# A change to a kernel

A Trainium2 kernel in Tile for eight cores. Each change is traced through the code before it is run; then its result is given, and at the end why.

## The inputs

From the reference program:

~~~python
D_MODEL = 1024
BATCH = 1
SEQ = 512
DEPTH = 1
N_META = 16
RET_HEADS = 4
RET_QK_DIM = D_MODEL // RET_HEADS
RET_WIDTH = 2 * D_MODEL
RET_V_DIM = RET_WIDTH // RET_HEADS
RET_CHUNK = 64
GLA_HEADS = 4
GLA_K_DIM = (D_MODEL // 2) // GLA_HEADS
GLA_WIDTH = D_MODEL
GLA_V_DIM = GLA_WIDTH // GLA_HEADS
GLA_GATE_RANK = 16
GLA_GATE_TAU = 16.0
GLA_CHUNK = 16
ROPE_BASE = 10000.0
EPS = 1e-6
IN_SIZES = (RET_HEADS * RET_QK_DIM, RET_HEADS * RET_QK_DIM, RET_WIDTH, RET_WIDTH,
            GLA_HEADS * GLA_K_DIM, GLA_HEADS * GLA_K_DIM, GLA_WIDTH, GLA_WIDTH,
            GLA_GATE_RANK, D_MODEL, D_MODEL)
IN_COLS = sum(IN_SIZES)
kernel_name = "hybrid_retention_gla_gated_merge"
_drawn_inputs = setup_float32
def setup_float32(seed: int = 0) -> dict:
    key = jax.random.key(0)
    ks = jax.random.split(key, 12)
    f = jnp.float32
    gk_dim = GLA_HEADS * GLA_K_DIM
    return {
        "x": jax.random.normal(ks[0], (BATCH, SEQ, D_MODEL), f),
        "meta_tokens": jax.random.normal(ks[1], (N_META, D_MODEL), f),
        "norm_gain": 1.0 + 0.02 * jax.random.normal(ks[2], (DEPTH, D_MODEL), f),
        "w_in": jax.random.normal(ks[3], (DEPTH, D_MODEL, IN_COLS), f) * D_MODEL ** -0.5,
        "w_gate_up": jax.random.normal(ks[4], (DEPTH, GLA_GATE_RANK, gk_dim), f) * GLA_GATE_RANK ** -0.5,
        "b_gate": 0.01 * jax.random.normal(ks[5], (DEPTH, gk_dim), f),
        "ret_norm_gain": 1.0 + 0.02 * jax.random.normal(ks[6], (DEPTH, RET_WIDTH), f),
        "gla_norm_gain": 1.0 + 0.02 * jax.random.normal(ks[7], (DEPTH, GLA_WIDTH), f),
        "w_branch_ret": jax.random.normal(ks[8], (DEPTH, RET_WIDTH, D_MODEL), f) * RET_WIDTH ** -0.5,
        "w_branch_gla": jax.random.normal(ks[9], (DEPTH, GLA_WIDTH, D_MODEL), f) * GLA_WIDTH ** -0.5,
        "w_out": jax.random.normal(ks[10], (DEPTH, D_MODEL, D_MODEL), f) * D_MODEL ** -0.5,
        "final_norm_gain": 1.0 + 0.02 * jax.random.normal(ks[11], (D_MODEL,), f),
    }
def setup_float32(seed=0):
    import zlib
    import numpy as np
    out = dict(_drawn_inputs(seed))
    spreads = {}
    factors = {'norm_gain': 3.193,
     'b_gate': 29.745,
     'ret_norm_gain': 31.427,
     'gla_norm_gain': 32.69,
     'final_norm_gain': 7.984}
    for name, (base, spread) in spreads.items():
        noise = np.random.default_rng([zlib.crc32(name.encode()), seed]).standard_normal(out[name].shape)
        drawn = base * np.exp(spread * noise) if base else spread * noise
        out[name] = __import__('jax').numpy.asarray(drawn.astype(out[name].dtype))
    for name, factor in factors.items():
        out[name] = (out[name] * factor).astype(out[name].dtype)
    return out
def setup_inputs():
    return {k: jnp.asarray(v).astype(jnp.bfloat16) for k, v in setup_float32(0).items()}
~~~

## The kernel

This version passes the check below. Parts that the changes do not touch are left out, as marked.

~~~python
import numpy as np
from concourse import bass, mybir
from concourse.libnrt import PhysicalAddress, TRN2_NUM_CORES_PER_NODE, get_dma_mask_from_physical, logical_to_physical_core_id
from concourse.kernels.custom_comms.operand import DstId, remote_transfer
BF = mybir.dt.bfloat16
F32 = mybir.dt.float32
ACT = mybir.ActivationFunctionType
ALU = mybir.AluOpType
EPS = 1e-6
GROUPS = [list(range(8))]
XR = 128
RW = 512 - XR
SW = 1024
GW = 256 + XR
def input_shard_spec():
    return {}
def rope_tables():
    half = 128
# ... lines 19 to 22 left out
    dec = np.zeros((4, 128, 10), np.float32)
# ... lines 24 to 33 left out
def body(tc, ins, outs):
# ... lines 35 to 39 left out
    cs_d = nc.inline_tensor(cs_np.astype(ml_dtypes.bfloat16), name="rope_cs")
# ... lines 41 to 45 left out
    with tc.sbuf_pool(name="const", bufs=1) as const, tc.sbuf_pool(name="main", bufs=1) as main, \
            tc.sbuf_pool(name="w2", bufs=1) as w2p, tc.sbuf_pool(name="pre", bufs=1) as pre, \
            tc.sbuf_pool(name="s2", bufs=1) as S2, tc.psum_pool(name="p2a", bufs=1) as P2A:
        xt = main.tile([128, 5, 1024], BF, name="xt")
        gain8 = const.tile([8, 128], BF, name="gain8")
        quadm = const.tile([128, 128], F32, name="quadm")
        w1 = main.tile([128, 8, 512], BF, name="w1")
        def w_src(col, n, k0=0, k1=8):
            return w_in[0, 128 * k0:128 * k1, bass.ds(col, n)].rearrange("(k p) c -> p k c", p=128)
        warm = const.tile([128, 512], BF, name="warm")
        neghalf = const.tile([128, 5], F32, name="neghalf")
        ident = const.tile([128, 128], BF, name="ident")
        ones = const.tile([128, 1], F32, name="ones")
        ss = main.tile([128, 5], F32, name="ss")
        pa = P2A.tile([128, 512], F32, name="pa")
        def warmup(n, w=512):
            for _ in range(n):
                nc.tensor.matmul(pa[:, 0:w], warm[:, 0:128], warm[:, 0:w], start=True, stop=True)
        fr_w = const.tile([128, 1], F32, name="fr_w")
        nc.vector.memset(warm[:], 0.0)
        nc.vector.memset(neghalf[:], -0.5)
        nc.vector.memset(ones[:], 1.0)
        nc.vector.memset(ss[:], 1.0)
        nc.vector.memset(xt[0:32, 4, :], 0.0)
        nc.gpsimd.memset(ident[:], 1.0)
        nc.gpsimd.affine_select(ident[:], ident[:], pattern=[[1, 128]], compare_op=ALU.is_equal, fill=0.0, base=0, channel_multiplier=-1)
        warmup(17, 256)
        nc.sync.dma_start(out=xt[:, 0, :], in_=x[0, 0:128, :])
        nc.scalar.dma_start(out=xt[:, 1, :], in_=x[0, 128:256, :])
        nc.scalar.dma_start(out=gain8[:], in_=ins["norm_gain"][0, :].rearrange("(k p) -> k p", p=128))
        nc.scalar.activation(fr_w[:], neghalf[:, 0:1], ACT.Square)
        pid = nc.partition_id()
        col1 = nc.s_assert_within(pid * 512 + (pid // 4) * 5136 + 2048, 2048, 2048 + 7 * 512 + 5136)
        nc.sync.dma_start(out=w1[:, 0:4, :], in_=w_src(col1, 512, 0, 4))
        nc.sync.dma_start(out=w1[:, 4:8, :], in_=w_src(col1, 512, 4, 8))
        trim = const.tile([128, 128], BF, name="trim")
        gainT = const.tile([128, 8], F32, name="gainT")
# ... lines 83 to 86 left out
        hg = pid % 4
# ... lines 88 to 92 left out
        dec = const.tile([128, 10], F32, name="dec")
        hg = nc.s_assert_within(hg, 0, 3)
# ... lines 95 to 103 left out
        def U(k, c0=0, c1=512):
            return uTa[:, k, c0:c1] if k < KS else uTb[:, k - KS, c0:c1]
        def UM(k, n=32):
            return uMa[:, k, 0:n] if k < KS else uMb[:, k - KS, 0:n]
        stage = main.tile([128, 4, SW], BF, name="stage")
        recv = main.tile([64, 8, SW], BF, name="recv")
        allf = [main.tile([128, 8, 256], BF, name=f"allf{i}") for i in range(2)]
        w2 = main.tile([128, 8, max(RW, GW)], BF, name="w2")
        v5 = main.tile([128, 5, 512], BF, name="v5")
        S5 = main.tile([128, 5, 512], BF, name="S5")
        G4 = xt[:, 0:4, 0:512]
        hgain = main.tile([128, 512], BF, name="hgain")
        wr = w2p.tile([128, 16, 1024], BF, name="wr")
        wg2 = w2p.tile([128, 8, 1024], BF, name="wg2")
        wo = w2p.tile([128, 8, 1024], BF, name="wo")
        xres = [main.tile([128, 256], BF, name=f"xres{i}") for i in range(2)]
        fgain = main.tile([128, 256], BF, name="fgain")
        R = main.tile([128, 5], F32, name="R")
        R2 = main.tile([128, 5], F32, name="R2")
        Rh = main.tile([128, 5], F32, name="Rh")
        Rs = main.tile([128, 4], F32, name="Rs")
        Rd = main.tile([128, 4], F32, name="Rd")
        nRd = main.tile([128, 1], F32, name="nRd")
        Rd2 = main.tile([128, 4], F32, name="Rd2")
# ... lines 128 to 130 left out
                pta = P.tile([128, KS, 128], BF, name="ps")
                ptb = P.tile([128, 8 - KS, 128], BF, name="ps")
            else:
                pt = P2A.tile([128, 8, 32], BF, name="pt0")
# ... lines 135 to 141 left out
        def sumsq(t):
            n = 128 if t < 4 else 32
            if t in (0, 2):
                sq = pre.tile([128, 1024], BF, name="sqd")
                nc.vector.tensor_tensor_reduce(sq[:n], xt[:n, t, :], xt[:n, t, :], 1.0 / 1024, 0.0, ALU.mult, ALU.add, ss[:n, t:t + 1])
            else:
                sq = pre.tile([128, 1024], BF, name="sqa")
                nc.scalar.activation(sq[:n], xt[:n, t, :], ACT.Square, scale=1.0 / 32, accum_out=ss[:n, t:t + 1])
        def rstd_a(a, b):
            nc.vector.tensor_scalar(R[:, a:b], ss[:, a:b], EPS, None, ALU.add)
            nc.gpsimd.tensor_tensor(R[:, a:b], R[:, a:b], neghalf[:, a:b], ALU.pow)
        def rstd_b(a, b):
            nc.vector.tensor_tensor(R2[:, a:b], R[:, a:b], R[:, a:b], ALU.mult)
        def load_k(dst, name, q):
            nc.sync.dma_start(out=dst[:, 4 * q:4 * q + 4, :], in_=ins[name][0, 512 * q:512 * q + 512, :].rearrange("(k p) c -> p k c", p=128))
        def load_phase2():
            nc.sync.dma_start(out=fgain[:], in_=ins["final_norm_gain"][:].rearrange("(g f) -> g f", g=4).unsqueeze(1).to_broadcast([4, 32, 256]))
            for X in range(2):
                for cg in range(4):
                    src = x[0, 256 * X:256 * X + 256, 256 * cg:256 * cg + 256].rearrange("(l c) f -> c l f", c=8)[bass.ds(pid, 1)]
                    nc.sync.dma_start(out=xres[X][32 * cg:32 * cg + 32, :], in_=src.rearrange("o l f -> (o l) f"))
            load_k(wg2, "w_branch_gla", 0)
            load_k(wg2, "w_branch_gla", 1)
            for q in range(3):
                load_k(wr, "w_branch_ret", q)
        def load_wo(q):
            nc.sync.dma_start(out=wo[:, 2 * q:2 * q + 2, :], in_=ins["w_out"][0, 256 * q:256 * q + 256, :].rearrange("(k p) c -> p k c", p=128))
        def proj512(P, ts, w, mid=None):
            pss = [P.tile([128, 512], F32, name="ps") for t in ts]
            for hf in range(2):
                for i, (ps, t) in enumerate(zip(pss, ts)):
                    for k in range(4 * hf, 4 * hf + 4):
                        nc.tensor.matmul(ps[:], U(k, 128 * t, 128 * t + 128), w[:, k, :], start=k == 0, stop=k == 7, skip_group_check=True)
                if hf == 0 and mid is not None:
                    mid()
            return pss
        def proj_first(P, w, early):
            pss = [P.tile([128, 512], F32, name="ps") for t in range(2)]
# ... lines 180 to 199 left out
        def ret_g(P, B, t):
            ps = P.tile([128, 512], F32, name="ps")
            for k in range(8):
                nc.tensor.matmul(ps[:, 0:RW], U(k, 128 * t, 128 * t + 128), w2[:, k, 0:RW], start=k == 0, stop=k == 7)
            sg = B.tile([128, RW], BF, name="sg")
            nc.scalar.activation(sg[:], ps[:, 0:RW], ACT.Silu, scale=R[:, t:t + 1])
            (nc.vector if t < 3 else nc.gpsimd).tensor_tensor(G4[:, t, 0:RW], sg[:], hgain[:, 0:RW], ALU.mult)
        def av_mm(P, t):
            ps = P.tile([128, 512], F32, name="ps")
# ... lines 209 to 221 left out
        def ret_av(P, B, t):
            ps = av_mm(P, t)
            mv, rs = av_stat(B, t, ps)
            av_out(B, t, ps, mv, rs)
        def av_out(B, t, ps, mv, rs):
            on = B.tile([128, 512], BF, name="on")
# ... lines 228 to 249 left out
            ps = P.tile([128, 512], F32, name="ps")
# ... lines 251 to 263 left out
        def gla_av(P, B, t):
# ... lines 265 to 271 left out
            ps = P.tile([128, 512], F32, name="ps")
# ... lines 273 to 276 left out
            nc.scalar.activation(junk[:], ps[:, 0:256], ACT.Square, scale=Rs[:, t:t + 1], accum_out=so[:])
            og = B.tile([128, 256], BF, name="og")
            nc.vector.tensor_scalar(so[:], so[:], EPS, None, ALU.add)
            nc.gpsimd.tensor_tensor(so[:], so[:], neghalf[:, 0:1], ALU.pow)
            nc.vector.tensor_tensor(og[:], ps[:, 0:256], G4[:, t, 0:256], ALU.mult)
            nc.vector.tensor_scalar(stage[:, t, 0:256], og[:], so[:], R[:, t:t + 1], ALU.mult, ALU.mult)
        def meta_v(ps, w, n):
            for kk in range(2):
                for j in range(4):
                    nc.tensor.matmul(ps[32 * j:32 * j + 32, 0:n], UM(2 * j + kk), w[:, 2 * j + kk, 0:n],
                                     start=kk == 0, stop=kk == 1, skip_group_check=True)
        with tc.collective(replica_groups=GROUPS, shared_outs=[recv[:], allf[0][:], allf[1][:]], sems=4) as cc:
            def a2a(t, c0, c1):
                cc.remote_dma_broadcast_einops(recv[16 * t:16 * t + 16, :, c0:c1], stage[:, t, c0:c1],
                                               remote_sem=cc.sems[t // 2], rearrange="R (r S) f -> S r R f")
            def a2a_early(t):
                a2a(t, 512, 1024)
            def a2a_late(t):
# ... lines 295 to 412 stand in the diff
                        wgk = A.tile([128, 8, 128], BF, name="wgk")
                        nc.sync.dma_start(out=wgk[:], in_=w_src(6656 + g * 128, 128))
                        wgq = A.tile([128, 8, 128], BF, name="wgq")
                        nc.sync.dma_start(out=wgq[:], in_=w_src(6144 + g * 128, 128))
                        wgv = A.tile([128, 8, 256], BF, name="wgv")
                        nc.sync.dma_start(out=wgv[:], in_=w_src(7168 + g * 256, 256))
                        nc.sync.dma_start(out=w2[:, :, 0:256], in_=w_src(8192 + g * 256, 256))
# ... lines 420 to 426 stand in the diff
                        psS = pa[:].rearrange("p (a b) -> p a b", a=4)
                        pv = proj_first(P, w1, True)
                        nc.vector.tensor_scalar(Rh[:, 0:2], R[:, 0:2], 0.5, None, ALU.mult)
                        rstd_b(0, 5)
                        tms = []
                        for t in range(2):
                            tm = B.tile([128, 512], BF, name="tm")
                            nc.scalar.activation(tm[:], pv[t][:], ACT.Tanh, scale=Rh[:, t:t + 1])
                            tms.append(tm)
                        nc.vector.tensor_scalar(nbg[:], bg16[:], -1.0, None, ALU.mult)
                        nc.vector.tensor_scalar(Rh[:, 2:4], R[:, 2:4], 0.5, None, ALU.mult)
                        nc.vector.tensor_scalar(Rs[:], R[:, 0:4], 1.0 / 16, None, ALU.mult)
                        dumm = A.tile([128, 1], F32, name="dumm")
                        nc.scalar.activation(dumm[:], neghalf[:, 0:1], ACT.Softplus)
                        pl = P.tile([128, 5, 16], F32, name="ps")
                        for t in range(5):
                            for k in range(8):
                                lhs = U(k, 128 * t, 128 * t + 128) if t < 4 else UM(k)
                                n = 128 if t < 4 else 32
                                nc.tensor.matmul(pl[0:n, t, :], lhs, wlr[:, k, :], start=k == 0, stop=k == 7, skip_group_check=True)
                        gln = A.tile([128, 5, 16], BF, name="gln")
                        nc.vector.tensor_tensor(gln[:, 0:4, :], pl[:, 0:4, :], R[:, 0:4].unsqueeze(2).to_broadcast([128, 4, 16]), ALU.mult)
# ... lines 449 to 451 left out
                        pk = P.tile([128, 512], F32, name="ps")
                        for k in range(8):
                            nc.tensor.matmul(pk[:], wgk[:, k, :], U(k), start=k == 0, stop=k == 7)
                        pgl = P.tile([16, 544], BF, name="ps")
# ... lines 456 to 460 left out
                        pm = P2A.tile([128, 32], F32, name="pt0")
# ... lines 462 to 464 left out
                        pq = P.tile([128, 512], F32, name="ps")
# ... lines 466 to 477 left out
                        psz = P.tile([128, 512], F32, name="ps")
                        nc.tensor.matmul(psz[:], wup[:], glrT[:, 16:528], start=True, stop=True)
                        pm = P2A.tile([128, 32], F32, name="pt0")
# ... lines 481 to 542 left out
                            ps = P.tile([128, 512], F32, name="ps")
# ... lines 544 to 569 left out
                        pg = [gla_gp(P, 0), gla_gp(P, 1)]
# ... lines 571 to 580 left out
                        ps = P.tile([128, 512], F32, name="ps")
                        nc.tensor.matmul(ps[:], kmr[:].rearrange("p a b -> p (a b)"), qm[:], start=True, stop=True)
                        nc.scalar.copy(Sm, ps[:])
                        ps = P.tile([128, 512], F32, name="ps")
# ... lines 585 to 587 left out
                        ps = P.tile([128, 512], F32, name="ps")
                        for m in range(2):
                            nc.tensor.matmul(ps[:, 256 * m:256 * m + 256], kl[512][:, 128 * m:128 * m + 128], ql[512][:, 256:512], start=True, stop=True, skip_group_check=True)
                        gla_ge(B, 0, pg[0])
                        gla_ge(B, 1, pg[1])
                        nc.vector.tensor_copy(S5[:, 2, :], ps[:])
                        gla_av(P, B, 0)
                        gla_av(P, B, 1)
                        gla_me(B, 2, pm2[0])
                        a2a_late(0)
                        a2a_late(1)
                        nc.gpsimd.memset(wr[0:1, 12, 0:1], 0.0)
                        load_k(wr, "w_branch_ret", 3)
                        a2a_early(2)
                        gla_m(P, B, (3,))
                        a2a_early(3)
                        gla_ge(B, 2, gla_gp(P, 2))
                        gla_av(P, B, 2)
                        a2a_late(2)
# ... lines 607 to 757 stand in the diff
~~~

## The check

Each version is built for the chip and then run in the instruction-level simulator with its race detector on. The run must end, and the outputs must be finite and agree with the reference within bounds. A version can fail by a data race, a semaphore race, a deadlock, NaN or inf, wrong values, a read of memory that it has not written, or a refusal by the build. The simulator fills memory that was never written with NaN and refuses most reads of bytes that still belong to an earlier tile. Tile gives a tile its slot at its first write; tiles of one tag take their slots in the order in which the code first writes them, while other ready work may be reordered; a deadlock over slots is found when the kernel is built.

## Change 1, to the kernel above

~~~diff
--- before.py
+++ after.py
@@ -295,118 +295,165 @@
                 a2a(t, 0, 512)
             def a2a_wait(X):
                 cc.wait_inc(cc.sems[X], 64, acquire=[recv[32 * X:32 * X + 32]])
-            with tc.sbuf_pool(name="ph1", bufs=2) as B, tc.psum_pool(name="p1", bufs=6) as P:
-                def prologue():
-                    pgn = P.tile([128, 8], BF, name="ps")
-                    nc.tensor.transpose(pgn[:], gain8[:], ident[0:8, 0:8])
-                    nc.vector.tensor_copy(gainT[:], pgn[:])
-                    xpose(P, 0)
-                    warmup(2)
-                    xpose(P, 1)
-                    warmup(2)
-                    sumsq(0)
-                    sumsq(1)
-                    nc.gpsimd.memset(trim[:], 1.0)
-                    nc.gpsimd.affine_select(trim[:], trim[:], pattern=[[1, 128]], compare_op=ALU.is_ge, fill=0.0, base=0, channel_multiplier=-1)
-                with tc.If(pid < 4) as cmp:
-                    h = nc.s_assert_within(pid, 0, 3)
-                    with tc.sbuf_pool(name="ra", bufs=1) as A:
-                        wk = A.tile([128, 8, 256], BF, name="wk")
-                        nc.sync.dma_start(out=wk[:], in_=w_src(1024 + h * 256, 256))
-                        wq = A.tile([128, 8, 256], BF, name="wq")
-                        nc.sync.dma_start(out=wq[:], in_=w_src(h * 256, 256))
-                        tk = A.tile([128, 2, 528], BF, name="tk")
-                        nc.sync.dma_start(out=tk[:], in_=cs_d[:, :, :])
-                        nc.sync.dma_start(out=w2[:, :, 0:256], in_=w_src(4096 + h * 512, 256))
-                        nc.sync.dma_start(out=w2[:, :, 256:RW], in_=w_src(4096 + h * 512 + 256, RW - 256))
-                        nc.sync.dma_start(out=hgain[:], in_=ins["ret_norm_gain"][0:1, bass.ds(h * 512, 512)].to_broadcast([128, 512]))
-                        load_phase2()
-                        prologue()
-                        kTm = A.tile([128, 2, 4, 32], BF, name="kTm")
-                        nc.gpsimd.memset(kTm[:], 0.0)
-                        vs = A.tile([128, 5], F32, name="vs")
-                        pv = proj_first(P, w1, False)
-                        rstd_b(0, 2)
-                        nc.vector.tensor_tensor(vs[:, 0:2], R2[:, 0:2], dec[:, 5:7], ALU.mult)
-                        nc.vector.tensor_scalar(v5[:, 0, :], pv[0][:], vs[:, 0:1], None, ALU.mult)
-                        nc.scalar.mul(v5[:, 1, :], pv[1][:], vs[:, 1:2])
-                        rstd_a(2, 5)
-                        rstd_b(2, 5)
-                        nc.vector.tensor_tensor(vs[:, 2:4], R2[:, 2:4], dec[:, 7:9], ALU.mult)
-                        pv = proj512(P, (2, 3), w1)
-                        nc.vector.tensor_scalar(v5[:, 2, :], pv[0][:], vs[:, 2:3], None, ALU.mult)
-                        nc.scalar.mul(v5[:, 3, :], pv[1][:], vs[:, 3:4])
-                        psm = P.tile([128, 512], F32, name="ps")
-                        meta_v(psm, w1, 512)
-                        nc.vector.tensor_tensor(Rd[:], R[:, 0:4], dec[:, 0:4], ALU.mult)
-                        nc.vector.tensor_tensor(Rd2[:], Rd[:], Rd[:], ALU.mult)
-                        nc.vector.tensor_scalar(nRd[:], Rd[:, 0:1], -1.0, None, ALU.mult)
-                        for t in range(4):
-                            nc.gpsimd.tensor_copy(G4[:, t, RW:512], hgain[:, RW:512])
-                        nc.gpsimd.memset(stage[:, :, 512:SW], 0.0)
-                        for t in range(4):
-                            a2a_early(t)
-                        kT = A.tile([128, 2, 528], BF, name="kT")
-                        qT = A.tile([128, 2, 512], BF, name="qT")
-                        for (w, dst, tab, meta) in ((wk, kT, tk, True), (wq, qT, tk[:, :, 16:528], False)):
-                            n = 528 if meta else 512
-                            raw = A.tile([128, 2, 528], BF, name="raw%d" % meta)
-                            for half in range(2):
-                                if meta and half == 1:
-                                    pm = P2A.tile([128, 32], F32, name="pt0")
-                                    nc.tensor.matmul(pm[:, 0:1], quadm[0:32, :], R2[0:32, 4:5], start=True, stop=True)
-                                    nc.vector.tensor_scalar(vs[:, 4:5], pm[:, 0:1], 1024.0, dec[:, 9:10], ALU.mult, ALU.mult)
-                                    nc.vector.tensor_scalar(v5[:, 4, :], psm[:], vs[:, 4:5], None, ALU.mult)
-                                ps = P.tile([128, 512], F32, name="ps")
-                                for k in range(8):
-                                    nc.tensor.matmul(ps[:], w[:, k, half * 128:half * 128 + 128], U(k), start=k == 0, stop=k == 7)
-                                nc.scalar.copy(raw[:, half, n - 512:n], ps[:])
-                                if meta:
-                                    pm = P2A.tile([128, 32], F32, name="pt0")
-                                    for k in range(8):
-                                        nc.tensor.matmul(pm[:, 0:16], w[:, k, half * 128:half * 128 + 128], UM(k, 16), start=k == 0, stop=k == 7)
-                                    nc.vector.tensor_copy(raw[:, half, 0:16], pm[:, 0:16])
-                            mc = A.tile([128, 2, 528], BF, name="mc%d" % meta)
-                            ms = A.tile([128, 2, 528], BF, name="ms%d" % meta)
-                            nc.vector.tensor_tensor(mc[:, :, 0:n], raw[:, :, 0:n], tab[:, 0:1, :].to_broadcast([128, 2, n]), ALU.mult)
-                            nc.vector.tensor_tensor(ms[:, :, 0:n], raw[:, :, 0:n], tab[:, 1:2, :].to_broadcast([128, 2, n]), ALU.mult)
-                            nc.vector.tensor_tensor(dst[:, 0, :], mc[:, 0, 0:n], ms[:, 1, 0:n], ALU.subtract)
-                            nc.vector.tensor_tensor(dst[:, 1, :], mc[:, 1, 0:n], ms[:, 0, 0:n], ALU.add)
-                            if meta:
-                                nc.vector.tensor_copy(kTm[:, :, :, 0:16], kT[:, :, 0:16].unsqueeze(2).to_broadcast([128, 2, 4, 16]))
-                        ret_g(P, B, 0)
-                        ret_g(P, B, 1)
-                        def scores(J):
-                            n = 512 - 128 * J
-                            ps = P.tile([128, 512], F32, name="ps")
-                            for half in range(2):
-                                nc.tensor.matmul(ps[:, 0:n], kT[:, half, 16 + 128 * J:144 + 128 * J], qT[:, half, 128 * J:512], start=half == 0, stop=half == 1)
-                            nc.vector.tensor_tensor(S5[:, J, 128 * J:128 * J + 128], ps[:, 0:128], trim[:], ALU.mult)
-                            if J < 3:
-                                nc.scalar.copy(S5[:, J, 128 * J + 128:512], ps[:, 128:n])
-                        scores(0)
-                        ps = P.tile([128, 512], F32, name="ps")
-                        for half in range(2):
-                            nc.tensor.matmul(ps[:], kTm[:, half].rearrange("p a b -> p (a b)"), qT[:, half, :], start=half == 0, stop=half == 1)
-                        nc.scalar.copy(S5[:, 4, :], ps[:])
-                        scores(1)
-                        scores(2)
-                        ret_av01(P, B)
-                        scores(3)
-                        a2a_late(0)
-                        a2a_late(1)
-                        nc.gpsimd.memset(wr[0:1, 12, 0:1], 0.0)
-                        load_k(wr, "w_branch_ret", 3)
-                        ret_g(P, B, 2)
-                        ret_av(P, B, 2)
-                        a2a_late(2)
-                        ret_g(P, B, 3)
-                        ret_av(P, B, 3)
-                        ps = P.tile([128, 512], F32, name="ps")
-                        for _ in range(4):
-                            nc.tensor.matmul(ps[:], warm[:, 0:128], warm[:], start=True, stop=True)
-                        a2a_late(3)
-                with cmp.Else():
+            def prologue(P):
+                pgn = P.tile([128, 8], BF, name="ps")
+                nc.tensor.transpose(pgn[:], gain8[:], ident[0:8, 0:8])
+                nc.vector.tensor_copy(gainT[:], pgn[:])
+                xpose(P, 0)
+                warmup(2)
+                xpose(P, 1)
+                warmup(2)
+                sumsq(0)
+                sumsq(1)
+                nc.gpsimd.memset(trim[:], 1.0)
+                nc.gpsimd.affine_select(trim[:], trim[:], pattern=[[1, 128]], compare_op=ALU.is_ge, fill=0.0, base=0, channel_multiplier=-1)
+            fins = [S2.tile([128, 256], BF, name=f"fin{X}") for X in range(2)]
+            def phase2(P2):
+                SRC = [(4 + j // 2, j % 2) for j in range(8)] + [(hh, b) for hh in range(4) for b in range(4)]
+                WK = [("g", j) for j in range(8)] + [("r", k) for k in range(16)]
+                gts = [S2.tile([128, 2, 256], BF, name=f"gt{X}") for X in range(2)]
+                oTs = [S2.tile([128, 24, 32], BF, name=f"oT{X}") for X in range(2)]
+                ptp = {(0, 8): (P2A, "pt0"), (8, 16): (P2A, "pa"), (16, 24): (P2, "pt2")}
+                pbr = [P2.tile([128, 256], F32, name=f"pb{X}") for X in range(2)]
+                pbg = {}
+                epst = S2.tile([128, 1], F32, name="epst")
+                dum2 = S2.tile([128, 1], F32, name="dum2")
+                nc.gpsimd.memset(epst[:], EPS)
+                def rxv(X):
+                    return recv[32 * X:32 * X + 32]
+                def gate(X):
+                    pg = P2.tile([128, 2, 256], F32, name="po")
+                    idx = ident[32 * X:32 * X + 32, 32 * X:32 * X + 32]
+                    for i in range(2):
+                        for cg in range(4):
+                            nc.tensor.matmul(pg[32 * cg:32 * cg + 32, i, :], idx, rxv(X)[:, 4 + cg // 2 + 2 * i, 512 + 256 * (cg % 2):768 + 256 * (cg % 2)],
+                                             start=True, stop=True, skip_group_check=True)
+                    nc.scalar.copy(gts[X][:], pg[:])
+                def gate_mul(X, eng):
+                    rx = rxv(X)
+                    eng.tensor_tensor(rx[:, 0:4, RW:512], rx[:, 0:4, RW:512], rx[:, 4:8, 256:GW], ALU.mult)
+                def trans(X, a, b, eng):
+                    idx = ident[32 * X:32 * X + 32, 32 * X:32 * X + 32]
+                    pool, nm = ptp[(a, b)]
+                    pt = pool.tile([128, b - a, 32], BF, name=nm)
+                    for j in range(a, b):
+                        s, blk = SRC[j]
+                        nc.tensor.transpose(pt[:, j - a, :], rxv(X)[:, s, 128 * blk:128 * blk + 128], idx)
+                    if eng is nc.scalar:
+                        eng.copy(oTs[X][:, a:b, :], pt[:])
+                    else:
+                        eng.tensor_copy(oTs[X][:, a:b, :], pt[:])
+                def branch(X, a, b):
+                    if a == 0:
+                        pbg[X] = P2.tile([128, 256], F32, name="pbg")
+                    for j in range(a, b):
+                        kind, k = WK[j]
+                        w, dst = (wg2, pbg[X]) if kind == "g" else (wr, pbr[X])
+                        first, last = j in (0, 8), j in (7, 23)
+                        for cg in range(4):
+                            nc.tensor.matmul(dst[32 * cg:32 * cg + 32, :], oTs[X][:, j, :], w[:, k, 256 * cg:256 * cg + 256],
+                                             start=first, stop=last, skip_group_check=True)
+                def merge_g(X):
+                    mm = S2.tile([128, 2, 256], BF, name=f"mm{X}")
+                    nc.vector.tensor_tensor(mm[:, 1, :], pbg[X][:], gts[X][:, 1, :], ALU.mult)
+                    return mm
+                def merge_rt(X, mm):
+                    for q in range(2):
+                        c = slice(128 * q, 128 * q + 128)
+                        nc.vector.tensor_tensor(mm[:, 0, c], pbr[X][:, c], gts[X][:, 0, c], ALU.mult)
+                    mT = S2.tile([128, 2, 128], BF, name=f"mT{X}")
+                    pt = [P2.tile([128, 128], F32, name="pt3"), P2A.tile([128, 128], F32, name="pt0")]
+                    for i in (1, 0):
+                        for q in range(2):
+                            nc.tensor.matmul(pt[q][:], mm[:, i, 128 * q:128 * q + 128], ident[:], start=i == 1, stop=i == 0, skip_group_check=True)
+                    nc.scalar.copy(mT[:, 0, :], pt[0][:])
+                    nc.vector.tensor_copy(mT[:, 1, :], pt[1][:])
+                    return mT
+                def resid(X):
+                    po = P2.tile([128, 256], F32, name="po" if X == 0 else "pbg")
+                    nc.tensor.matmul(po[:], ident[:], xres[X][:], start=True, stop=False, skip_group_check=True)
+                    return po
+                def merge_b(X, mT, po):
+                    for k in (0, 2, 4, 6, 1, 3, 5, 7):
+                        for cg in range(4):
+                            nc.tensor.matmul(po[32 * cg:32 * cg + 32, :], mT[:, k % 2, 32 * (k // 2):32 * (k // 2) + 32], wo[:, k, 256 * cg:256 * cg + 256],
+                                             start=False, stop=k == 7, skip_group_check=True)
+                    hh = S2.tile([128, 256], BF, name="hh")
+                    fs = S2.tile([128, 1], F32, name=f"fs{X}")
+                    nc.scalar.activation(hh[:], po[:], ACT.Square, accum_out=fs[:])
+                    hg_ = S2.tile([128, 256], F32, name="hg")
+                    nc.vector.tensor_tensor(hg_[:], po[:], fgain[:], ALU.mult)
+                    return fs, hg_
+                def rnorm(X, fs):
+                    pf = P2.tile([128, 1], F32, name="pt2")
+                    nc.tensor.matmul(pf[:], quadm[:], fs[:], start=True, stop=True)
+                    fr = S2.tile([128, 1], F32, name=f"fr{X}")
+                    nc.scalar.activation(fr[:], pf[:], ACT.Sqrt, bias=epst[:])
+                    return fr
+                def final(X, hg_, fr):
+                    nc.vector.reciprocal(fr[:], fr[:])
+                    fin = fins[X]
+                    nc.vector.tensor_scalar(fin[:], hg_[:], fr[:], None, ALU.mult)
+                a2a_wait(0)
+                a2a_wait(1)
+                trans(0, 0, 8, nc.scalar)
+                gate_mul(0, nc.vector)
+                nc.vector.memset(wo[0:1, 0, 0:1], 0.0)
+                load_wo(0)
+                load_wo(1)
+                trans(0, 8, 16, nc.vector)
+                gate(0)
+                branch(0, 0, 8)
+                trans(0, 16, 24, nc.vector)
+                branch(0, 8, 16)
+                mm0 = merge_g(0)
+                trans(1, 0, 8, nc.scalar)
+                gate_mul(1, nc.vector)
+                nc.vector.memset(wo[0:1, 4, 0:1], 0.0)
+                load_wo(2)
+                load_wo(3)
+                trans(1, 8, 16, nc.vector)
+                gate(1)
+                branch(0, 16, 24)
+                trans(1, 16, 24, nc.scalar)
+                nc.scalar.activation(dum2[:], neghalf[:, 0:1], ACT.Sqrt, bias=ones[:], scale=0.0)
+                branch(1, 0, 8)
+                mT = merge_rt(0, mm0)
+                mm1 = merge_g(1)
+                po0 = resid(0)
+                branch(1, 8, 14)
+                fs0, hg0 = merge_b(0, mT, po0)
+                branch(1, 14, 18)
+                fr0 = rnorm(0, fs0)
+                branch(1, 18, 24)
+                po1 = resid(1)
+                mT = merge_rt(1, mm1)
+                final(0, hg0, fr0)
+                fs1, hg1 = merge_b(1, mT, po1)
+                fr1 = rnorm(1, fs1)
+                final(1, hg1, fr1)
+            def send(X):
+                node = TRN2_NUM_CORES_PER_NODE
+                for arm in tc.SwitchCoreId([mybir.EngineType.Pool], n=2 * node):
+                    base = arm.logical - arm.logical % 8
+                    ph = [logical_to_physical_core_id((base + r) % node, arm.node_id_4, trn_type="TRN2") for r in range(8)]
+                    rank = arm.logical % 8
+                    assert ph[rank] == arm.pa.phys
+                    masks = [get_dma_mask_from_physical(p, ph[0]) for p in ph]
+                    dst = PhysicalAddress.from_phys(ph[0])
+                    cc.remote_dma_fused([remote_transfer(
+                        dst_ids=[DstId(rid=dst.rid, pnc=dst.pnc)], dma_engine_mask=masks[rank],
+                        remote_sem=cc.sems[2 + X].sem, src=fins[X][:], dst=allf[X][:, rank, :])])
+                    if rank == 0:
+                        cc.wait_inc(cc.sems[2 + X], sum(bin(m).count("1") for m in masks), acquire=[allf[X][:]])
+            def store(X):
+                with tc.If(pid == 0):
+                    for g2 in range(2):
+                        eng = nc.sync if g2 == 0 else nc.scalar
+                        eng.dma_start(out=out[0, 256 * X:256 * X + 256, 512 * g2:512 * g2 + 512].rearrange("(l c) (g f) -> g l c f", c=8, g=2),
+                                      in_=allf[X][64 * g2:64 * g2 + 64, :, :])
+            with tc.If(pid >= 4) as cmp:
+                with tc.sbuf_pool(name="gB", bufs=2) as B, tc.psum_pool(name="gP", bufs=6) as P:
                     g = nc.s_assert_within(pid, 4, 7) - 4
                     with tc.sbuf_pool(name="ga", bufs=1) as A, tc.sbuf_pool(name="gb", bufs=2) as C:
                         nc.gpsimd.dma_start(out=tri_t[:], in_=tri_d[:, :].rearrange("p (a b) -> p a b", a=4))
@@ -420,7 +467,7 @@
                         nc.sync.dma_start(out=w2[:, :, 256:GW], in_=w_src(4096 + RW + g * 512, XR))
                         nc.sync.dma_start(out=hgain[:, 0:256], in_=ins["gla_norm_gain"][0:1, bass.ds(g * 256, 256)].to_broadcast([128, 256]))
                         load_phase2()
-                        prologue()
+                        prologue(P)
                         kmr = A.tile([128, 4, 32], BF, name="kmr")
                         nc.gpsimd.memset(kmr[:], 0.0)
                         nc.gpsimd.memset(Sd, 0.0)
@@ -607,151 +654,107 @@
                         gla_ge(B, 3, gla_gp(P, 3))
                         gla_av(P, B, 3)
                         a2a_late(3)
-            with tc.psum_pool(name="p2", bufs=1) as P2:
-                SRC = [(4 + j // 2, j % 2) for j in range(8)] + [(hh, b) for hh in range(4) for b in range(4)]
-                WK = [("g", j) for j in range(8)] + [("r", k) for k in range(16)]
-                gts = [S2.tile([128, 2, 256], BF, name=f"gt{X}") for X in range(2)]
-                oTs = [S2.tile([128, 24, 32], BF, name=f"oT{X}") for X in range(2)]
-                ptp = {(0, 8): (P2A, "pt0"), (8, 16): (P2A, "pa"), (16, 24): (P2, "pt2")}
-                pbr = [P2.tile([128, 256], F32, name=f"pb{X}") for X in range(2)]
-                pbg = {}
-                epst = S2.tile([128, 1], F32, name="epst")
-                dum2 = S2.tile([128, 1], F32, name="dum2")
-                nc.gpsimd.memset(epst[:], EPS)
-                def rxv(X):
-                    return recv[32 * X:32 * X + 32]
-                def gate(X):
-                    pg = P2.tile([128, 2, 256], F32, name="po")
-                    idx = ident[32 * X:32 * X + 32, 32 * X:32 * X + 32]
-                    for i in range(2):
-                        for cg in range(4):
-                            nc.tensor.matmul(pg[32 * cg:32 * cg + 32, i, :], idx, rxv(X)[:, 4 + cg // 2 + 2 * i, 512 + 256 * (cg % 2):768 + 256 * (cg % 2)],
-                                             start=True, stop=True, skip_group_check=True)
-                    nc.scalar.copy(gts[X][:], pg[:])
-                def gate_mul(X, eng):
-                    rx = rxv(X)
-                    eng.tensor_tensor(rx[:, 0:4, RW:512], rx[:, 0:4, RW:512], rx[:, 4:8, 256:GW], ALU.mult)
-                def trans(X, a, b, eng):
-                    idx = ident[32 * X:32 * X + 32, 32 * X:32 * X + 32]
-                    pool, nm = ptp[(a, b)]
-                    pt = pool.tile([128, b - a, 32], BF, name=nm)
-                    for j in range(a, b):
-                        s, blk = SRC[j]
-                        nc.tensor.transpose(pt[:, j - a, :], rxv(X)[:, s, 128 * blk:128 * blk + 128], idx)
-                    if eng is nc.scalar:
-                        eng.copy(oTs[X][:, a:b, :], pt[:])
-                    else:
-                        eng.tensor_copy(oTs[X][:, a:b, :], pt[:])
-                def branch(X, a, b):
-                    if a == 0:
-                        pbg[X] = P2.tile([128, 256], F32, name="pbg")
-                    for j in range(a, b):
-                        kind, k = WK[j]
-                        w, dst = (wg2, pbg[X]) if kind == "g" else (wr, pbr[X])
-                        first, last = j in (0, 8), j in (7, 23)
-                        for cg in range(4):
-                            nc.tensor.matmul(dst[32 * cg:32 * cg + 32, :], oTs[X][:, j, :], w[:, k, 256 * cg:256 * cg + 256],
-                                             start=first, stop=last, skip_group_check=True)
-                def merge_g(X):
-                    mm = S2.tile([128, 2, 256], BF, name=f"mm{X}")
-                    nc.vector.tensor_tensor(mm[:, 1, :], pbg[X][:], gts[X][:, 1, :], ALU.mult)
-                    return mm
-                def merge_rt(X, mm):
-                    for q in range(2):
-                        c = slice(128 * q, 128 * q + 128)
-                        nc.vector.tensor_tensor(mm[:, 0, c], pbr[X][:, c], gts[X][:, 0, c], ALU.mult)
-                    mT = S2.tile([128, 2, 128], BF, name=f"mT{X}")
-                    pt = [P2.tile([128, 128], F32, name="pt3"), P2A.tile([128, 128], F32, name="pt0")]
-                    for i in (1, 0):
-                        for q in range(2):
-                            nc.tensor.matmul(pt[q][:], mm[:, i, 128 * q:128 * q + 128], ident[:], start=i == 1, stop=i == 0, skip_group_check=True)
-                    nc.scalar.copy(mT[:, 0, :], pt[0][:])
-                    nc.vector.tensor_copy(mT[:, 1, :], pt[1][:])
-                    return mT
-                def resid(X):
-                    po = P2.tile([128, 256], F32, name="po" if X == 0 else "pbg")
-                    nc.tensor.matmul(po[:], ident[:], xres[X][:], start=True, stop=False, skip_group_check=True)
-                    return po
-                def merge_b(X, mT, po):
-                    for k in (0, 2, 4, 6, 1, 3, 5, 7):
-                        for cg in range(4):
-                            nc.tensor.matmul(po[32 * cg:32 * cg + 32, :], mT[:, k % 2, 32 * (k // 2):32 * (k // 2) + 32], wo[:, k, 256 * cg:256 * cg + 256],
-                                             start=False, stop=k == 7, skip_group_check=True)
-                    hh = S2.tile([128, 256], BF, name="hh")
-                    fs = S2.tile([128, 1], F32, name=f"fs{X}")
-                    nc.scalar.activation(hh[:], po[:], ACT.Square, accum_out=fs[:])
-                    hg_ = S2.tile([128, 256], F32, name="hg")
-                    nc.vector.tensor_tensor(hg_[:], po[:], fgain[:], ALU.mult)
-                    return fs, hg_
-                def rnorm(X, fs):
-                    pf = P2.tile([128, 1], F32, name="pt2")
-                    nc.tensor.matmul(pf[:], quadm[:], fs[:], start=True, stop=True)
-                    fr = S2.tile([128, 1], F32, name=f"fr{X}")
-                    nc.scalar.activation(fr[:], pf[:], ACT.Sqrt, bias=epst[:])
-                    return fr
-                def final(X, hg_, fr):
-                    nc.vector.reciprocal(fr[:], fr[:])
-                    fin = S2.tile([128, 256], BF, name=f"fin{X}")
-                    nc.vector.tensor_scalar(fin[:], hg_[:], fr[:], None, ALU.mult)
-                    node = TRN2_NUM_CORES_PER_NODE
-                    for arm in tc.SwitchCoreId([mybir.EngineType.Pool], n=2 * node):
-                        base = arm.logical - arm.logical % 8
-                        ph = [logical_to_physical_core_id((base + r) % node, arm.node_id_4, trn_type="TRN2") for r in range(8)]
-                        rank = arm.logical % 8
-                        assert ph[rank] == arm.pa.phys
-                        masks = [get_dma_mask_from_physical(p, ph[0]) for p in ph]
-                        dst = PhysicalAddress.from_phys(ph[0])
-                        cc.remote_dma_fused([remote_transfer(
-                            dst_ids=[DstId(rid=dst.rid, pnc=dst.pnc)], dma_engine_mask=masks[rank],
-                            remote_sem=cc.sems[2 + X].sem, src=fin[:], dst=allf[X][:, rank, :])])
-                        if rank == 0:
-                            cc.wait_inc(cc.sems[2 + X], sum(bin(m).count("1") for m in masks), acquire=[allf[X][:]])
-                def store(X):
-                    with tc.If(pid == 0):
-                        for g2 in range(2):
-                            eng = nc.sync if g2 == 0 else nc.scalar
-                            eng.dma_start(out=out[0, 256 * X:256 * X + 256, 512 * g2:512 * g2 + 512].rearrange("(l c) (g f) -> g l c f", c=8, g=2),
-                                          in_=allf[X][64 * g2:64 * g2 + 64, :, :])
-                pw = P2.tile([128, 512], F32, name="pt3")
-                for _ in range(4):
-                    nc.tensor.matmul(pw[:], warm[:, 0:128], warm[:], start=True, stop=True)
-                a2a_wait(0)
-                a2a_wait(1)
-                trans(0, 0, 8, nc.scalar)
-                gate_mul(0, nc.vector)
-                nc.vector.memset(wo[0:1, 0, 0:1], 0.0)
-                load_wo(0)
-                load_wo(1)
-                trans(0, 8, 16, nc.vector)
-                gate(0)
-                branch(0, 0, 8)
-                trans(0, 16, 24, nc.vector)
-                branch(0, 8, 16)
-                mm0 = merge_g(0)
-                trans(1, 0, 8, nc.scalar)
-                gate_mul(1, nc.vector)
-                nc.vector.memset(wo[0:1, 4, 0:1], 0.0)
-                load_wo(2)
-                load_wo(3)
-                trans(1, 8, 16, nc.vector)
-                gate(1)
-                branch(0, 16, 24)
-                trans(1, 16, 24, nc.scalar)
-                nc.scalar.activation(dum2[:], neghalf[:, 0:1], ACT.Sqrt, bias=ones[:], scale=0.0)
-                branch(1, 0, 8)
-                mT = merge_rt(0, mm0)
-                mm1 = merge_g(1)
-                po0 = resid(0)
-                branch(1, 8, 14)
-                fs0, hg0 = merge_b(0, mT, po0)
-                branch(1, 14, 18)
-                fr0 = rnorm(0, fs0)
-                branch(1, 18, 24)
-                po1 = resid(1)
-                mT = merge_rt(1, mm1)
-                final(0, hg0, fr0)
-                fs1, hg1 = merge_b(1, mT, po1)
-                fr1 = rnorm(1, fs1)
-                store(0)
-                final(1, hg1, fr1)
-                store(1)
+                with tc.psum_pool(name="gP2", bufs=1) as P2:
+                    phase2(P2)
+            with cmp.Else():
+                with tc.sbuf_pool(name="rB", bufs=2) as B, tc.psum_pool(name="rP", bufs=6) as P:
+                    h = nc.s_assert_within(pid, 0, 3)
+                    with tc.sbuf_pool(name="ra", bufs=1) as A:
+                        wk = A.tile([128, 8, 256], BF, name="wk")
+                        nc.sync.dma_start(out=wk[:], in_=w_src(1024 + h * 256, 256))
+                        wq = A.tile([128, 8, 256], BF, name="wq")
+                        nc.sync.dma_start(out=wq[:], in_=w_src(h * 256, 256))
+                        tk = A.tile([128, 2, 528], BF, name="tk")
+                        nc.sync.dma_start(out=tk[:], in_=cs_d[:, :, :])
+                        nc.sync.dma_start(out=w2[:, :, 0:256], in_=w_src(4096 + h * 512, 256))
+                        nc.sync.dma_start(out=w2[:, :, 256:RW], in_=w_src(4096 + h * 512 + 256, RW - 256))
+                        nc.sync.dma_start(out=hgain[:], in_=ins["ret_norm_gain"][0:1, bass.ds(h * 512, 512)].to_broadcast([128, 512]))
+                        load_phase2()
+                        prologue(P)
+                        kTm = A.tile([128, 2, 4, 32], BF, name="kTm")
+                        nc.gpsimd.memset(kTm[:], 0.0)
+                        vs = A.tile([128, 5], F32, name="vs")
+                        pv = proj_first(P, w1, False)
+                        rstd_b(0, 2)
+                        nc.vector.tensor_tensor(vs[:, 0:2], R2[:, 0:2], dec[:, 5:7], ALU.mult)
+                        nc.vector.tensor_scalar(v5[:, 0, :], pv[0][:], vs[:, 0:1], None, ALU.mult)
+                        nc.scalar.mul(v5[:, 1, :], pv[1][:], vs[:, 1:2])
+                        rstd_a(2, 5)
+                        rstd_b(2, 5)
+                        nc.vector.tensor_tensor(vs[:, 2:4], R2[:, 2:4], dec[:, 7:9], ALU.mult)
+                        pv = proj512(P, (2, 3), w1)
+                        nc.vector.tensor_scalar(v5[:, 2, :], pv[0][:], vs[:, 2:3], None, ALU.mult)
+                        nc.scalar.mul(v5[:, 3, :], pv[1][:], vs[:, 3:4])
+                        psm = P.tile([128, 512], F32, name="ps")
+                        meta_v(psm, w1, 512)
+                        nc.vector.tensor_tensor(Rd[:], R[:, 0:4], dec[:, 0:4], ALU.mult)
+                        nc.vector.tensor_tensor(Rd2[:], Rd[:], Rd[:], ALU.mult)
+                        nc.vector.tensor_scalar(nRd[:], Rd[:, 0:1], -1.0, None, ALU.mult)
+                        for t in range(4):
+                            nc.gpsimd.tensor_copy(G4[:, t, RW:512], hgain[:, RW:512])
+                        nc.gpsimd.memset(stage[:, :, 512:SW], 0.0)
+                        for t in range(4):
+                            a2a_early(t)
+                        kT = A.tile([128, 2, 528], BF, name="kT")
+                        qT = A.tile([128, 2, 512], BF, name="qT")
+                        for (w, dst, tab, meta) in ((wk, kT, tk, True), (wq, qT, tk[:, :, 16:528], False)):
+                            n = 528 if meta else 512
+                            raw = A.tile([128, 2, 528], BF, name="raw%d" % meta)
+                            for half in range(2):
+                                if meta and half == 1:
+                                    pm = P2A.tile([128, 32], F32, name="pt0")
+                                    nc.tensor.matmul(pm[:, 0:1], quadm[0:32, :], R2[0:32, 4:5], start=True, stop=True)
+                                    nc.vector.tensor_scalar(vs[:, 4:5], pm[:, 0:1], 1024.0, dec[:, 9:10], ALU.mult, ALU.mult)
+                                    nc.vector.tensor_scalar(v5[:, 4, :], psm[:], vs[:, 4:5], None, ALU.mult)
+                                ps = P.tile([128, 512], F32, name="ps")
+                                for k in range(8):
+                                    nc.tensor.matmul(ps[:], w[:, k, half * 128:half * 128 + 128], U(k), start=k == 0, stop=k == 7)
+                                nc.scalar.copy(raw[:, half, n - 512:n], ps[:])
+                                if meta:
+                                    pm = P2A.tile([128, 32], F32, name="pt0")
+                                    for k in range(8):
+                                        nc.tensor.matmul(pm[:, 0:16], w[:, k, half * 128:half * 128 + 128], UM(k, 16), start=k == 0, stop=k == 7)
+                                    nc.vector.tensor_copy(raw[:, half, 0:16], pm[:, 0:16])
+                            mc = A.tile([128, 2, 528], BF, name="mc%d" % meta)
+                            ms = A.tile([128, 2, 528], BF, name="ms%d" % meta)
+                            nc.vector.tensor_tensor(mc[:, :, 0:n], raw[:, :, 0:n], tab[:, 0:1, :].to_broadcast([128, 2, n]), ALU.mult)
+                            nc.vector.tensor_tensor(ms[:, :, 0:n], raw[:, :, 0:n], tab[:, 1:2, :].to_broadcast([128, 2, n]), ALU.mult)
+                            nc.vector.tensor_tensor(dst[:, 0, :], mc[:, 0, 0:n], ms[:, 1, 0:n], ALU.subtract)
+                            nc.vector.tensor_tensor(dst[:, 1, :], mc[:, 1, 0:n], ms[:, 0, 0:n], ALU.add)
+                            if meta:
+                                nc.vector.tensor_copy(kTm[:, :, :, 0:16], kT[:, :, 0:16].unsqueeze(2).to_broadcast([128, 2, 4, 16]))
+                        ret_g(P, B, 0)
+                        ret_g(P, B, 1)
+                        def scores(J):
+                            n = 512 - 128 * J
+                            ps = P.tile([128, 512], F32, name="ps")
+                            for half in range(2):
+                                nc.tensor.matmul(ps[:, 0:n], kT[:, half, 16 + 128 * J:144 + 128 * J], qT[:, half, 128 * J:512], start=half == 0, stop=half == 1)
+                            nc.vector.tensor_tensor(S5[:, J, 128 * J:128 * J + 128], ps[:, 0:128], trim[:], ALU.mult)
+                            if J < 3:
+                                nc.scalar.copy(S5[:, J, 128 * J + 128:512], ps[:, 128:n])
+                        scores(0)
+                        ps = P.tile([128, 512], F32, name="ps")
+                        for half in range(2):
+                            nc.tensor.matmul(ps[:], kTm[:, half].rearrange("p a b -> p (a b)"), qT[:, half, :], start=half == 0, stop=half == 1)
+                        nc.scalar.copy(S5[:, 4, :], ps[:])
+                        scores(1)
+                        scores(2)
+                        ret_av01(P, B)
+                        scores(3)
+                        a2a_late(0)
+                        a2a_late(1)
+                        nc.gpsimd.memset(wr[0:1, 12, 0:1], 0.0)
+                        load_k(wr, "w_branch_ret", 3)
+                        ret_g(P, B, 2)
+                        ret_av(P, B, 2)
+                        a2a_late(2)
+                        ret_g(P, B, 3)
+                        ret_av(P, B, 3)
+                        a2a_late(3)
+                with tc.psum_pool(name="rP2", bufs=1) as P2:
+                    phase2(P2)
+            send(0)
+            store(0)
+            send(1)
+            store(1)
~~~

### Trace

1. The diff, in its order.
 - `prologue` becomes `prologue(P)` and moves out of the pool block. It still calls `warmup(2)` twice, so it still writes `pa`.
 - `fins` is two S2 tiles (`fin0`, `fin1`), created before the branch.
 - Phase 2 becomes `phase2(P2)`, with S2 tags `gt`, `oT`, `epst`, `dum2`, `mm`, `mT`, `hh`, `fs`, `hg`, `fr`, PSUM tags `pb0`, `pb1`, `po`, `pbg`, `pt2`, `pt3` in P2, and P2A tags `pt0` and `pa`.
 - `send(X)` and `store(X)` are split off and run after the branch, with semaphores 2 and 3.
 - The branch is inverted: `tc.If(pid >= 4)` holds the GLA arm and `phase2`, and `cmp.Else()` holds the retention arm and `phase2`. Pool `ph1`/`p1` becomes `gB`/`gP` and `rB`/`rP`, and `p2` becomes `gP2` and `rP2`.
 - Two groups of four warm matmuls are dropped: one into `ps`, one into the `pw` tile of tag `pt3`.

2. PSUM space. P2A has two tags, `pa` and `pt0`, at bufs 1, so 2 banks. `gP` has tag `ps` at bufs 6, so 6 banks, making 8 in all. `gP` closes at the dedent before `gP2` opens. `gP2` has six tags at one bank each: `po` is 2×256×4 = 2048 bytes, exactly one bank, and `pb0`, `pb1`, `pbg`, `pt2`, `pt3` are smaller. That is again 2 + 6 = 8. The Else arm repeats this. The space closes.

3. Semaphores. Does `a2a_wait` in both arms count twice? `cc.wait_inc(cc.sems[X], 64, acquire=[recv[32 * X:32 * X + 32]])` now appears in each arm, and one core runs one arm. A wait on one semaphore in several arms already exists: `if rank == 0: cc.wait_inc(cc.sems[2 + X], ...)` is traced for every arm with `arm.logical % 8 == 0`. The increments are untouched: sems 0 and 1 come from `cc.sems[t // 2]` for t = 0..3, and 2 and 3 from `send`. Every core reaches all four of its `a2a_late` and `a2a_early` calls before its own wait, so no core withholds a send. Nothing here hangs by count.

4. Final send and store. `fins[X]` is first written in `final`, as `nc.vector.tensor_scalar(fin[:], hg_[:], fr[:], None, ALU.mult)`, in whichever arm runs, and read by `send(X)` after the branch. Both arms write both tiles, so no core sends unwritten bytes. Rank 0 waits on sem 2 in `send(0)` with acquire of `allf[0]`, then `store(0)` reads it; likewise for X = 1. The order closes.

5. S2 tags over two calls. The second call creates new tiles under the same tags at bufs 1. `gt0` of the If arm has its last reader, `merge_rt(0, mm0)`, in that arm, so its release precedes the Else arm's first write of the new `gt0`. The same holds for `oT`, `mm`, `mT`, `fs`, `hg`, `fr`, `epst` and `dum2`: their Python handles are locals of the call. `fins` is shared and created once, so it needs no second slot. These close.

6. P2A tag `pt0`. Each use makes a fresh tile (`pm = P2A.tile([128, 32], F32, name="pt0")`, `xpose`'s `pt`, `trans(X, 0, 8)`, `merge_rt`), and none is held across the arms. In the If arm's `phase2` the last is `merge_rt(1, mm1)`, read by `nc.vector.tensor_copy(mT[:, 1, :], pt[1][:])` there. The Else arm's `xpose` may reach `pt0` next, with that tile already finished. Closed.

7. P2A tag `pa`. The question is whether the long-lived handle `pa` is still needed after a newer `pa` tile must take its slot.
 - The first tile is `pa = P2A.tile([128, 512], F32, name="pa")`, with bufs 1, first written by `warmup(17, 256)` before the branch. Call it pa#0.
 - In the If arm, `prologue(P)` writes pa#0 through `warmup`, and `psS = pa[:].rearrange(...)` uses it.
 - Then `phase2` runs `trans(0, 8, 16, nc.vector)`. `ptp[(8, 16)]` is `(P2A, "pa")`, so `pt = pool.tile([128, b - a, 32], BF, name=nm)` is pa#1, first written by the transpose of j = 8.
 - `trans(1, 8, 16, nc.vector)` makes pa#2 in the same arm. With one slot, pa#1 needs pa#0 released.
 - In the Else arm, `prologue(P)` is called again, and its two `warmup(2)` run `nc.tensor.matmul(pa[:, 0:w], warm[:, 0:128], warm[:, 0:w], start=True, stop=True)`. The name `pa` was never rebound, so this is pa#0: four more accesses, written after pa#1 and pa#2.

8. Consequence. A tile's release depends on all its accessors. The accessors of pa#0 include the four matmuls in the Else arm. The first write of pa#1, inside the If block, waits for that release. The Else block follows the If block, and each is scheduled as one unit whose instructions do not interleave with outside ones, so the Else matmuls cannot be brought ahead of the transpose. The transpose waits for a release that waits for the Else arm, and the Else arm waits for the If block to be scheduled. This is a cycle over the single `pa` slot. That a core runs only one arm does not help, because slots are assigned as the whole program is built.

9. Same tag before the change. `p2` stood after both arms, so all uses of pa#0 (`prologue` in either arm, `psS`) came before the first `trans(0, 8, 16)`, and the slot passed on once. The change places a `phase2` inside the If, where pa#0, written before it and used in both arms, still holds the slot, which is what opens the cycle.

10. Other handles across the arms. `recv`, `wo`, `wr`, `wg2`, `xres`, `fgain`, `w2`, `xt` and `stage` are single tiles with no second allocation shown, so no slot changes hands. The `wo[0:1, 0, 0:1]` memset and `load_wo(0)` occur once per arm on the same tile and are ordered there by tile tracking. The removed warm matmuls fed nothing: `pw` and that last `ps` were not read. These close.

11. Weighing. Semaphores, PSUM space, `fins` and the S2 tags hold. The `pa` slot cycle does not depend on timing: it lies in program order with bufs 1, and it is met while the kernel is built, before any run. The forecast is a deadlock over the slot of tag `pa`, found at build.

Verdict before the run: it deadlocks (chance of passing: 5 in 100).

### Result

The version deadlocked.

~~~text
concourse.bass_interp.DeadlockException: Deadlock detected!
Tile pa_792 (needed by I-793, InstMatmult from kernel.py::341) is waiting for a slot of tag 'pa' (without tag= or offset=, a tile's tag is its name) of pool 'p2a' (bufs=1); all of that tag's slots are held by pa_123.
If the tiles on a line above must be live at the same time, raise bufs= for their tag or give some of them another tag.
Core 0, ins I-794, InstMatmult from kernel.py::341 deadlocked waiting for instruction I-793, InstMatmult from kernel.py::341 to start in instruction I-794
Core 0, ins I-795, InstMatmult from kernel.py::341 deadlocked waiting for instruction I-793, InstMatmult from kernel.py::341 to start in instruction I-795
Core 0, ins I-797, InstMatmult from kernel.py::341 deadlocked waiting for instruction I-795, InstMatmult from kernels/tile_own_3
~~~

## Trying a fix

Steps 7 and 8 of the trace found this fault: `pa_123` is pa#0, and `pa_792`, first written by the transpose of I-793, is pa#1 of pool `p2a`, bufs=1. The repair needs another slot for `trans(X, 8, 16)`; tag `pt3` costs no bank.

~~~diff
--- before.py
+++ after.py
@@ -314,5 +314,5 @@
                 gts = [S2.tile([128, 2, 256], BF, name=f"gt{X}") for X in range(2)]
                 oTs = [S2.tile([128, 24, 32], BF, name=f"oT{X}") for X in range(2)]
-                ptp = {(0, 8): (P2A, "pt0"), (8, 16): (P2A, "pa"), (16, 24): (P2, "pt2")}
+                ptp = {(0, 8): (P2A, "pt0"), (8, 16): (P2, "pt3"), (16, 24): (P2, "pt2")}
                 pbr = [P2.tile([128, 256], F32, name=f"pb{X}") for X in range(2)]
                 pbg = {}
~~~

Tag `pa` then has one tile, live through both arms. In each arm `pt3` passes from `trans(0, 8, 16)` to `trans(1, 8, 16)` and then to the two `merge_rt` calls, each tile copied out before the next is first written. Its 512 bytes fit the bank, so PSUM stays at 8. The risk is a fault hidden behind this one: the Else arm's sends into `recv` are traced after the If arm's reads of it. That leaves real doubt. Chance of passing: 70 in 100.

The patched version passed the check.

The pass confirms that the shared `pa` slot stopped the build and that the forecast's doubt about sends into `recv` found no fault; the patched version was not run on a chip. The patch cures the fault and keeps the change. It gives up `pt3` being free for `merge_rt(0, mm0)`, whose first matmul there must now wait for the copy of `trans(1, 8, 16)`. A fresh `pa` tile in each arm, passed to `warmup` and `psS`, is another place to mend.

## Why change 1 failed

The rule that decides the case is that a tile keeps its slot until all its accessors in the program are done, whichever arm they stand in, and, if it is written before an If and used inside it, until that If with its Else ends. The first part comes from the Tile pipeline, where a tile's release depends on every accessor. Before the change, phase 2 stood after both arms, so every printed use of the old handle came ahead of the next tile of its tag.

On a chip. The build stops while the instructions are being ordered, so no program exists and nothing reaches a chip.

The trace in hindsight. Steps 7 and 8 decided it. Step 3 is false in part: "Every core reaches all four of its `a2a_late` and `a2a_early` calls before its own wait, so no core withholds a send" treats `cc.wait_inc` as an executing wait, but by default it only declares the count, and later accesses of `recv` wait for it. Step 4's "Rank 0 waits on sem 2 in `send(0)`" slips in the same way: no wait runs there, and it is the later read of `allf[0]` in `store(0)` that waits for the count. The failing run settled the `pa` doubt only; the closings on semaphore counts, `fins` and S2 tags agree with the patched version's pass. Step 9's "the slot passed on once" miscounts: before the change the slot passed from pa#0 to the tile of `trans(0, 8, 16)` and from that to the tile of `trans(1, 8, 16)`, so twice. Step 6 leans on `xpose`, partly left out, and step 3 on the GLA arm's `a2a_early` calls for t = 0 and 1, which are not printed.

To carry over. When code that first writes a new tile of a tag moves ahead of other code in program order, as into the first arm of an If, check whether older tiles of that tag that the later code still uses, the other arm included, or that are used both before the If and inside it, fill all of the tag's slots.
